# A change to a kernel

A Trainium2 kernel in raw Bass. Each change is traced through the code before it is run; then its result is given, and at the end why.

## The inputs

From the reference program:

~~~python
D_MODEL = 1024
BATCH = 1
SEQ = 512
DEPTH = 2
CHUNK = 64
Q_BLOCK = 128
RMS_EPS = 1e-6
ROPE_THETA = 500000.0
MLA_ROPE_THETA = 10000.0
MACARON_WEIGHT = 0.5
N_MOD = 9
D_FF = 2816
FOX_HEADS = 8
FOX_HD = 64
FOX_GATE_BIAS = 3.0
DSA_HEADS = 8
DSA_HD = 64
DSA_ROT = DSA_HD // 4
IDX_HEADS = 4
IDX_HD = 64
IDX_ROT = IDX_HD // 4
DSA_TOPK_MAX = 256
MLA_HEADS = 8
MLA_NOPE = 128
MLA_ROPE = 64
MLA_V = 128
MLA_Q_LORA = 384
MLA_KV_LORA = 256
MLA_DOWN = MLA_Q_LORA + MLA_KV_LORA + MLA_ROPE
HYB_SIZES = (FOX_HEADS * FOX_HD, FOX_HEADS * FOX_HD, FOX_HEADS * FOX_HD, FOX_HEADS,
             DSA_HEADS * DSA_HD, DSA_HEADS * DSA_HD, DSA_HEADS * DSA_HD,
             IDX_HEADS * IDX_HD, IDX_HEADS, IDX_HD)
HYB_IN = sum(HYB_SIZES)
HYB_OUT = FOX_HEADS * FOX_HD + DSA_HEADS * DSA_HD
N_EVEN = (DEPTH + 1) // 2
N_ODD = DEPTH // 2
D_FF_2 = 4 * D_MODEL
EPS = 1e-6
NEG_BIG = -1e30
M_HEADS = 4
M_DIM = D_MODEL // 16
M_WIDTH = M_HEADS * M_DIM
M_CONV = 4
M_CHUNK = 128
def setup_inputs(seed=0):
    out = dict(first_inputs(seed))
    for name, value in second_inputs(seed + 1).items():
        if name != "x":
            out[name + "_2"] = value
    return out
def setup_inputs(seed=0):
    import zlib
    import numpy as np
    out = dict(_drawn_inputs(seed))
    spreads = {}
    factors = {'norm_g': 5.083,
     'fox_b_f': 3.504,
     'mla_q_norm': 8.0,
     'mla_kv_norm': 8.0,
     'mlstm_norm_g_2': 8.0,
     'diff_q_norm_g_2': 7.515,
     'diff_k_norm_g_2': 7.57,
     'diff_subln_g_2': 4.37,
     'hgrn_lb_param_2': 3.283,
     'hgrn_norm_g_2': 8.0}
    for name, (base, spread) in spreads.items():
        noise = np.random.default_rng([zlib.crc32(name.encode()), seed]).standard_normal(out[name].shape)
        drawn = base * np.exp(spread * noise) if base else spread * noise
        out[name] = __import__('jax').numpy.asarray(drawn.astype(out[name].dtype))
    for name, factor in factors.items():
        out[name] = (out[name] * factor).astype(out[name].dtype)
    return out
~~~

## The kernel

This version passes the check below. Parts that the changes do not touch are left out, as marked.

~~~python
import math
from contextlib import ExitStack
import numpy as np
import concourse.bass as bass
from concourse import mybir
F32 = mybir.dt.float32
F32R = mybir.dt.float32r
I32 = mybir.dt.int32
U32 = mybir.dt.uint32
ALU = mybir.AluOpType
ACT = mybir.ActivationFunctionType
AX = mybir.AxisListType
P = 128
T = 512
NB = T // P
D = 1024
DC = D // P
# ... lines 18 to 21 left out
DEPTH = 2
# ... lines 23 to 31 left out
DIFF_H = 4
RING = 4
# ... lines 34 to 46 left out
COFF2, NCONST2 = _offsets(CONSTS2)
# ... lines 48 to 59 left out
        for ch, per in chains:
# ... lines 61 to 74 left out
        self.it, self.per, self.base = None, 0, 0
    def enter(self, per):
        self.base, self.per = self.n, per
# ... lines 78 to 80 left out
        self.it = None
# ... lines 82 to 85 left out
class Place:
# ... lines 87 to 91 left out
        self.norm = self.sq = self.silu = self.tu = self.ur = 0
        self.rope = self.unit = self.prob = self.head = 0
        self.seen = {}
    def got(self, name, n=1):
        self.seen[name] = self.seen.get(name, 0) + n
        self.eng.wait_ge(self.sems(name), self.seen[name])
    def passed(self, name, n=1):
        self.seen[name] = self.seen.get(name, 0) + n
    def groups_taken(self):
        if self.group:
            self.eng.wait_ge(self.sems("lin_taken0"), (self.group + 1) // 2)
        if self.group > 1:
            self.eng.wait_ge(self.sems("lin_taken1"), self.group // 2)
    def chunk_final(self, c, per):
        g = self.group - DC // per + c // per
        if self.group:
            self.eng.wait_ge(self.sems(f"lin_taken{g % 2}"), g // 2 + 1)
# ... lines 109 to 112 left out
XQ, XK, XO, AQ, AK, HQ, HF, HG, GI, GF, XV, AV, HV, SP = 0, 2, 4, 6, 10, 14, 16, 18, 20, 21, 22, 24, 28, 30
def build(nc, x, small, consts, consts2, pos, adab, w, out):
    with ExitStack() as ctx:
        sems = {}
        def s(name):
            if name not in sems:
                sems[name] = ctx.enter_context(nc.semaphore(name))
            return sems[name]
# ... lines 121 to 130 left out
        big = sb("big", [P, 32, T])
        wk = sb("wk", [P, 6, T])
        tabs = sb("tabs", [P, 4, T])
        ring = sb("ring", [P, RING, SLAB])
        S = sb("S", [P, 2, T])
        E = sb("E", [P, 4, T])
# ... lines 137 to 146 left out
        rt = sb("rt", [P, T])
        rstd = sb("rstd", [P, T])
        sq = sb("sq", [P, 2, T])
        st = sb("st", [P, 64])
# ... lines 151 to 159 left out
        posi = big[:, 24, :].bitcast(I32)
        sqa = wk[:, 3, :]
        tmpf = tmp[:, :, :].rearrange("p a b -> p (a b)")
        cst2 = ada_in[:, :, :].rearrange("p a b -> p (a b)")
# ... lines 164 to 175 stand in the diff
            return sm[:, SOFF[name][0] + a:SOFF[name][0] + a + n]
        def blk(b):
            return slice(b * P, (b + 1) * P)
# ... lines 179 to 185 left out
        xv, av, hv = vals(XV, 256), vals(AV, T), vals(HV, 256)
# ... lines 187 to 210 left out
        def _(sp):
# ... lines 212 to 215 left out
            def load_ada(a, it):
                if a >= 2:
                    sp.wait_ge(s("ada_summed"), at(a - 1, it, RING))
                src = w["ada"][a] if isinstance(it, int) else w["ada"][it * RING + a]
# ... lines 220 to 223 left out
            for name, n, width, _, _ in ORDER:
                n_ada = beside(pl, name)
                if name == consts2_at:
                    sp.wait_ge(s("ada_summed"), N_ADA)
                    sp.dma_start(cst2[:, 0:NCONST2], consts2).then_inc(s("const2_in"), 16)
                def load(k, it):
# ... lines 230 to 232 left out
                    src = w[name][k] if isinstance(it, int) else w[name][it * RING + k]
                    sp.dma_start(ring[:, slab % RING, 0:width], src).then_inc(s(f"w_in{slab % RING}"), 16)
# ... lines 235 to 244 left out
        def _(pe):
            pl = Place(pe, s)
            def mm(o, lhsT, rhs, start=True, stop=True):
                return pe.matmul(o, lhsT=lhsT, rhs=rhs, start=start, stop=stop)
            def ada_sum(a, it):
                pe.wait_ge(s("ada_summed"), at(a + 1, it, RING))
# ... lines 251 to 257 stand in the diff
                def products(o, c, n_c, a, b):
                    passes = ((a[0], b[0]), (a[0], b[1]), (a[1], b[0])) if cut else ((a, b),)
                    for i, (x_, y_) in enumerate(passes):
                        last = mm(o, x_, y_, start=c == 0 and i == 0, stop=c == n_c - 1 and i == len(passes) - 1)
                    return last
                def body(k, it):
# ... lines 264 to 273 left out
                    def weights(cols):
# ... lines 275 to 280 left out
                    elif kind == "fm":
                        for c in range(width // 256):
                            for f in range(2):
                                last = products(LP[p][:, f, :], c, width // 256,
                                                weights(slice(c * 256 + f * P, c * 256 + f * P + P)), src(c))
                    else:
                        for b in range(NB):
                            for c in range(width // 256):
# ... lines 289 to 294 stand in the diff
                pl.slab += n
                pl.group += n
                pl.ada += n_ada
                pl.cut += n if cut else 0
            def square_sum(n, weights):
                if pl.norm:
                    pe.wait_ge(s("rt_ready"), pl.norm)
                for c in range(n):
                    pe.wait_ge(s("sq_ready"), pl.sq + c + 1)
                    mm(XB[0][:, :], weights, sq[:, c % 2, :], start=c == 0, stop=c == n - 1)\
                        .then_inc(s("sq_used"), 1)
# ... lines 306 to 312 stand in the diff
                    pl.sq += 1
                    pl.norm += 1
            def total_sum():
                if pl.norm:
                    pe.wait_ge(s("rt_ready"), pl.norm)
                pl.got("squares_summed")
                mm(XB[0][:, :], cc("ones"), sqa).then_inc(s("total_ready"), 1)
                pl.norm += 1
            def norm(high):
# ... lines 322 to 324 left out
                used = set()
                def src(c):
# ... lines 327 to 331 left out
            def hidden_src(n, per=1):
                first, high, low = pl.low, big_r[:, 0:n, :], big_r[:, n:2 * n, :]
                pl.low += n // per
                used = set()
                def src(c):
                    if c // per not in used:
                        used.add(c // per)
                        pe.wait_ge(s("h_cut"), first + c // per + 1)
                    return high[:, c, :], low[:, c, :]
                return src
            def ffn(up, down):
                src = norm(u_hi1)
                linear(up + "a", "fm", src)
                linear(down + "a", "down", hidden_src(FC // 2))
                linear(up + "b", "fm", src)
# ... lines 347 to 354 stand in the diff
                pl.rope += len(chunks)
            def attention(heads, score, val, hd, maps=1):
                per = P // hd
# ... lines 358 to 362 left out
                for n in range(n_units + 3):
                    if n < n_units:
                        hh, qb = divmod(n, NB)
                        for m in range(maps):
# ... lines 367 to 369 left out
                            score(hh, m, qb, XB[k % 2]).then_inc(s("scores_done"), 1)
                    if 0 <= n - 2 < n_units:
# ... lines 372 to 376 left out
                        src = wk[:, 4 + k % 2, :] if maps == 2 else E[:, k % 4, :]
# ... lines 378 to 406 left out
            src = norm(u_hi1)
# ... lines 408 to 413 left out
            def fox_score(hh, _, qb, bank):
                W = (qb + 1) * P
# ... lines 416 to 448 left out
            def mla_score(hh, _, qb, bank):
                W = (qb + 1) * P
# ... lines 451 to 455 left out
            linear("mlao", "fm", lambda c: u[:, c, :])
            ffn("gu11", "dn11")
            pe.wait_ge(s("const2_in"), 16)
            total_sum()
# ... lines 460 to 469 stand in the diff
                attention(DIFF_H, diff_score, lambda hh, b: av[:, b, blk(hh)], P, maps=2)
                square_sums(DIFF_H, cc("ones"))
                pl.got("gates_rows")
                for b in range(NB):
                    last = mm(XB[3][:, 4 * b:4 * b + 4], gate_row(slice(0, 4), 3)[:, blk(b)], cc("ident")[0:4, 0:4])
                last.then_inc(s("a_cols"), 1)
                pl.got("conv_silu", 4)
                u0 = l * 4 * NB
# ... lines 478 to 485 left out
                for n in range(4 * NB + 1):
                    hh, b = divmod(n, NB)
                    if n < 4 * NB:
                        if b == 0:
                            if l * 4 + hh:
                                pe.wait_ge(s("g_taken"), l * 4 + hh)
                            mm(XB[0][:, :], cc("ident")[0:4, hh:hh + 1].to_broadcast([4, P]),
                               gate_row(slice(0, 4), 5)).then_inc(s("g_ready"), 1)
                        if u0 + n >= 2:
                            pe.wait_ge(s("ms_ready"), u0 + n - 1)
                        mm(XB[1 + n % 2][:, 0:T - b * P], big[half(hh), XK + hh // 2, blk(b)],
                           big[half(hh), XQ + hh // 2, b * P:T]).then_inc(s("mqk_done"), 1)
                    if n:
                        weighted(n - 1)
                pl.got("em_rows")
# ... lines 501 to 507 stand in the diff
                    for step in range(10):
                        pl.got("z_ready")
                        for j in range(2):
# ... lines 511 to 542 left out
                src = norm(u_hi2)
# ... lines 544 to 547 left out
        def _(act):
            pl = Place(act, s)
            def f(o, i, fn, **kw):
                return act.activation(o, i, fn, **kw)
            def rms(srcs, size):
                for c, src in enumerate(srcs):
                    if pl.sq + c >= 2:
                        act.wait_ge(s("sq_used"), pl.sq + c - 1)
                    f(sq[:, c % 2, :], src, ACT.Square).then_inc(s("sq_ready"), 1)
                pl.sq += len(srcs)
                act.wait_ge(s("sq_used"), pl.sq)
                if pl.norm:
# ... lines 560 to 580 stand in the diff
                act.wait_ge(s(f"w_in{slot}"), at(16 * (slab // RING + 1), it, 16))
                if q >= 2:
                    act.wait_ge(s("lin_done"), at(CUT_SLABS[q - 2][0] + 1, it, RING))
                f(w_hi[:, q % 2, 0:width], ring[:, slot, 0:width], ACT.Copy).then_inc(s("w_high"), 1)
            def layer(name, take=None, last=False):
                n = WIDTH[name][0]
                def body(k, it):
                    if take:
                        take(k, it)
                    high(pl.cut + k + 2, it)
                slab_loop(act, n - 2, body)
                for k in (n - 2, n - 1):
                    if take:
                        take(k, 0)
                    if not last:
                        high(pl.cut + k + 2)
                pl.slab += n
                pl.group += n
                pl.cut += n
            def high_input(dst, shift=None):
                for c in range(DC + 1):
                    if c < DC:
                        act.wait_ge(s("u_scaled"), pl.tu + c + 1)
                        if shift is not None:
                            f(u[:, c, :], u[:, c, :], ACT.Identity, bias=mod[:, shift + c:shift + c + 1])\
                                .then_inc(s("u_shifted"), 1)
                    if c:
                        if shift is not None:
# ... lines 609 to 622 stand in the diff
                pl.passed("sq_added", DC - 1)
                pl.got("total_ready")
                if pl.norm:
                    act.wait_ge(s("rstd_ready"), pl.norm)
                f(rt[:, :], XB[0][:, :], ACT.Sqrt, scale=1.0 / D, bias=cc("eps")).then_inc(s("rt_ready"), 1)
                pl.norm += 1
# ... lines 629 to 632 left out
            def ffn(l, j, up, down, per=1):
                first = up == "gu00"
                cut_at = () if first else (4, 6) if per == 2 else (7,)
# ... lines 636 to 639 left out
                for part in "ab":
                    g0, s0 = pl.group, pl.slab
                    def silu(k, it):
                        act.wait_ge(s("lin_done"), at(s0 + k + 1, it, RING))
                        p = (g0 + k) % 2
# ... lines 645 to 654 stand in the diff
                u0, p0 = pl.unit, pl.prob
                for n in range(n_units + 2):
                    if n < n_units:
                        W = (n % NB + 1) * P
                        for m in range(maps):
                            k = u0 + n * maps + m
                            act.wait_ge(s("smax_done"), k + 1)
                            if maps == 2:
                                if p0 + n >= 2:
                                    act.wait_ge(s("probs_done"), p0 + n - 1)
                            elif p0 + n >= 4:
                                act.wait_ge(s("transposed"), p0 + n - 3)
                            e = (2 * (p0 + n) + m) % 4 if maps == 2 else (p0 + n) % 4
                            f(E[:, e, 0:W], S[:, k % 2, 0:W], ACT.Exp, scale=scale, bias=stat[:, k % 4, 0:1],
                              accum_out=stat[:, k % 4, 1:2]).then_inc(s("exp_done"), 1)
                    if n >= 2:
                        k = p0 + n - 2
                        W = ((n - 2) % NB + 1) * P
                        act.wait_ge(s("transposed"), k + 1)
                        if k >= 2:
                            act.wait_ge(s("pv_done"), k - 1)
                        f(ET[:, k % 2, 0:W], XB[2 + k % 2][:, 0:W], ACT.Copy).then_inc(s("pt_done"), 1)
                pl.unit += n_units * maps
# ... lines 678 to 683 stand in the diff
            high(pl.cut + 1)
            layer("hyb")
            layer("hybv", last=True)
            def log_sigmoid_parts(row):
                pl.got("gate_abs")
                r = slice(0, row)
                f(gate_row(r, 2), gate_row(r, 2), ACT.Exp, scale=-1.0).then_inc(s("scalar_chain"), 1)
                pl.got("scalar_chain")
                f(gate_row(r, 2), gate_row(r, 2), ACT.Ln, bias=1.0).then_inc(s("gate_ln"), 1)
            log_sigmoid_parts(8)
            for n in range(3 * IDX_H):
# ... lines 695 to 697 left out
                W = (n // IDX_H + 2) * P
                f(S[:, n % 2, 0:W], XB[n % 2][:, 0:W], ACT.Relu, scale=0.125).then_inc(s("idx_relu"), 1)
# ... lines 700 to 713 left out
            skip("mlav")
            attention(MLA_H, 192.0 ** -0.5, P)
            skip("mlao")
# ... lines 717 to 746 stand in the diff
                    bias = tokw[:, 4 * b + hh:4 * b + hh + 1]
                    last = f(E[:, n % 4, 0:P], wk[:, 2 + n % 2, 0:P], ACT.Exp, bias=bias)
                    if b < NB - 1:
                        last = f(E[:, n % 4, P:T - b * P], wk[:, hh % 2, (b + 1) * P:T], ACT.Exp, bias=bias)
# ... lines 751 to 754 left out
                for cp in range(2):
                    f(big[:, HQ + cp, :], big[:, HQ + cp, :], ACT.Silu)
                    f(big[:, HG + cp, :], big[:, HG + cp, :], ACT.Silu)
                    f(wk[:, 4, :], big[:, HF + cp, :], ACT.Sigmoid, scale=-1.0).then_inc(s("scalar_chain"), 1)
# ... lines 759 to 762 left out
                    for step in range(1, 10):
# ... lines 764 to 766 left out
                        f(S[:, step % 2, :], wk[:, step % 2, :], ACT.Exp).then_inc(s("ex_ready"), 1)
# ... lines 768 to 783 left out
        def _(gp):
# ... lines 785 to 790 left out
            def layer(name, take=None, last=False):
                n = WIDTH[name][0]
                def body(k, it):
                    if take:
                        take(k, it)
                    rest(pl.cut + k + 2, it)
                slab_loop(gp, n - 2, body)
                for k in (n - 2, n - 1):
                    if take:
                        take(k, 0)
                    if not last:
                        rest(pl.cut + k + 2)
                pl.group += n
                pl.cut += n
            def skip(*names):
                pl.group += sum(WIDTH[x_][0] for x_ in names)
            def low_hidden(n, per):
                g0, first = pl.group, pl.low
                pl.low += n // per
                def take(k, it):
                    p = (g0 + k) % 2
                    gp.wait_ge(s("h_high"), at(first + k + 1, it, RING))
                    a = k * per
                    hi, lo = (slice(c, c + per) if isinstance(it, int) else bass.ds(it * per * RING + c, per)
                              for c in (a, n + a))
                    src = tmp[:, p, (2 - per) * T:2 * T].rearrange("p (a b) -> p a b", a=per)
                    gp.tensor_tensor(big_r[:, lo, :], src, big_r[:, hi, :].bitcast(F32), ALU.subtract)\
                        .then_inc(s("h_cut"), 1)
# ... lines 819 to 845 left out
            def turn(chunks, t):
                for i, c in enumerate(chunks):
                    k = pl.rope + i
                    if k >= 2:
                        gp.wait_ge(s("rope_done"), k - 1)
                    gp.wait_ge(s("rot_done"), k + 1)
                    gp.tensor_tensor(S[:, k % 2, :], big[:, c, :], t, ALU.mult).then_inc(s("rope_cos"), 1)
                pl.rope += len(chunks)
# ... lines 854 to 898 left out
        def _(dve):
            pl = Place(dve, s)
            link = Chain(dve, s("vector_chain"))
            tt, ts, stt = dve.tensor_tensor, dve.tensor_scalar, dve.scalar_tensor_tensor
            def ada_acc_(a, it):
# ... lines 904 to 906 left out
                for c in range(1, DC):
                    ins = stt(ada_acc[:, :], wv[:, c * 256:(c + 1) * 256], csil[:, c:c + 1], ada_acc[:, :],
# ... lines 909 to 922 left out
            def take(name, body):
                n = WIDTH[name][0]
                n_ada = beside(pl, name)
                def one(k, it):
                    dve.wait_ge(s("lin_done"), at(pl.slab + k + 1, it, RING))
                    body(k, it, (pl.group + k) % 2)
                    if n_ada == n or k < n_ada:
                        ada_take(UP0 + pl.ada + k, it)
                        a = UP0 + 1 + pl.ada + k
                        if a < N_ADA or not isinstance(it, int):
                            ada_acc_(a, it)
                slab_loop(dve, n, one, chains=[(link, DC - 1)] if n_ada == n else (),
                          peel=4 if pl.slab == 0 else n_ada if 0 < n_ada < n else None)
                pl.slab += n
                pl.group += n
                pl.ada += n_ada
# ... lines 939 to 941 left out
            def root(i=0):
                dve.wait_ge(s("rt_ready"), pl.norm + 1)
                pl.norm += 1
                dve.reciprocal(rstds[i % 2], rts[i % 2]).then_inc(s("rstd_ready"), 1)
                dve.wait_ge(s("rstd_ready"), pl.norm)
            def scale_in(dst, gains):
                root()
                for c in range(DC):
                    stt(dst[:, c, :], h[:, c, :], gains[:, c:c + 1], rstd[:, :], ALU.mult, ALU.mult)\
                        .then_inc(s("u_scaled"), 1)
# ... lines 952 to 964 left out
            def cut_hidden(k, it, p, first, per, product):
# ... lines 966 to 970 left out
                ts(big_r[:, dyn(big, k, it, per, per), :], o, 1.0, None, ALU.mult).then_inc(s("h_high"), 1)
            def hidden(k, it, p):
# ... lines 973 to 986 stand in the diff
                    link(ts(wk[:, 1, :], wk[:, 0, :], cc(freq), None, ALU.mult))
                    link(ts(wk[:, 2, :], wk[:, 1, :], 1 / (2 * math.pi), 0.25 * quarter, ALU.mult, ALU.add))
                    link(ts(wk[:, 2, :], wk[:, 2, :], MAGIC, None, ALU.add))
                    link(ts(wk[:, 2, :], wk[:, 2, :], MAGIC, None, ALU.subtract))
                    link(stt(wk[:, 1, :], wk[:, 2, :], -C1, wk[:, 1, :], ALU.mult, ALU.add))
                    link(stt(wk[:, 1, :], wk[:, 2, :], -C2, wk[:, 1, :], ALU.mult, ALU.add))
                    link(stt(wk[:, 1, :], wk[:, 2, :], -C3, wk[:, 1, :], ALU.mult, ALU.add))
# ... lines 994 to 999 stand in the diff
                    ada_acc_(UP0, 0)
                def add(k, it, p):
                    at_ = dyn(h, k, it, 1, 1)
                    o, g = h[:, at_, :], gate[:, at_]
                    stt(o, LP[p][:, 0:1, :], g, o, ALU.mult, ALU.add).then_inc(s(f"lin_taken{p}"), 1)
                for part in "ab":
                    take(up + part, hidden)
                    pl.silu += FC // 2
# ... lines 1008 to 1015 stand in the diff
            def residual(l, j, name):
                mod_gate(l, j, 1.0)
                def add(k, it, p):
                    for i in range(2):
                        c = 2 * k + i
                        ins = stt(h[:, c, :], LP[p][:, i, :], gate[:, c:c + 1], h[:, c, :], ALU.mult, ALU.add)
                    ins.then_inc(s(f"lin_taken{p}"), 1)
# ... lines 1023 to 1029 left out
            def tokens(dsts):
                def body(k, it, p):
                    ts(dsts[k], LPF[p].rearrange("p (t c) -> p t c", c=256), 1.0, None, ALU.mult)\
                        .then_inc(s(f"lin_taken{p}"), 1)
                return body
            def turn(chunks, t):
                for i, c in enumerate(chunks):
                    k = pl.rope + i
                    dve.wait_ge(s("rot_done"), k + 1)
                    link(tt(wk[:, k % 2, :], t, XB[1 + k % 2][:, :], ALU.mult))
                    dve.wait_ge(s("rope_cos"), k + 1)
                    tt(big[:, c, :], wk[:, k % 2, :], S[:, k % 2, :], ALU.add).then_inc(s("rope_done"), 1)
                pl.rope += len(chunks)
                dve.wait_ge(s("rope_done"), pl.rope)
            def attention(heads, scale, hd, mask, dst, maps=1, lam=None, beside=None):
                per = P // hd
# ... lines 1046 to 1050 left out
                for n in range(n_units + 3):
                    if n < n_units:
                        qb = n % NB
                        W = (qb + 1) * P
# ... lines 1055 to 1064 left out
                    if 1 <= n <= n_units:
                        i = n - 1
                        W = (i % NB + 1) * P
# ... lines 1068 to 1090 left out
            def log_sigmoid(src, rows, bias):
                link(ts(gate_row(rows, 0), src, bias, None, ALU.add))
                link(ts(gate_row(rows, 1), gate_row(rows, 0), 0.0, None, ALU.min))
                stt(gate_row(rows, 2), gate_row(rows, 0), -1.0, gate_row(rows, 0), ALU.mult, ALU.max).then_inc(s("gate_abs"), 1)
                pl.got("gate_ln")
                link(tt(gate_row(rows, 0), gate_row(rows, 1), gate_row(rows, 2), ALU.subtract))
            dve.wait_ge(s("const_in"), 80)
# ... lines 1098 to 1103 stand in the diff
            take("hyb", plain(0))
            take("hybv", tokens([fv[:, :, 0:256], fv[:, :, 256:512], dv[:, :, 0:256], dv[:, :, 256:512]]))
            turn(list(range(DQ, DQ + 8)) + [IQ, IQ + 1, IK], tabs[:, 0, :])
# ... lines 1107 to 1111 left out
            ts(gate_row(r8, 0), gate_row(r8, 1), -8.0, None, ALU.mult).then_inc(s("cum_ready"), 1)
            pl.got("iw_raw")
            link(ts(tokw[:, :], XB[3][:, 0:16], 0.5, None, ALU.mult))
            def causal(qb, W):
# ... lines 1116 to 1120 left out
            for qb in range(1, NB):
                W, sc = (qb + 1) * P, scores(qb)
                for i in range(IDX_H):
# ... lines 1124 to 1126 left out
                    if i == 0:
                        ins = ts(sc, S[:, n % 2, 0:W], iwc, None, ALU.mult)
                    else:
                        ins = stt(sc, S[:, n % 2, 0:W], iwc, sc, ALU.mult, ALU.add)
# ... lines 1131 to 1133 left out
            def select(r):
# ... lines 1135 to 1137 left out
                src = work if i else sc
# ... lines 1139 to 1163 left out
            for c0, n, name in ((CQ, 3, "q_norm"), (CKV, 2, "kv_norm")):
                root()
                for c in range(n):
                    ins = stt(big[:, c0 + c, :], big[:, c0 + c, :], sp_(name, c), rstd[:, :], ALU.mult, ALU.mult)
                ins.then_inc(s("latent_ready"), 1)
                pl.got("latent_ready")
            take("mlaq", plain(QN))
            take("mlak", plain(KN))
            take("mlav", tokens(mv))
            turn([KR] + list(range(QR, QR + 4)), tabs[:, 2, :])
# ... lines 1174 to 1236 stand in the diff
                link(dve.tensor_tensor_scan(gate_row(r4, 4), ones_row(r4), gate_row(r4, 0), 0.0,
                                            ALU.mult, ALU.add))
# ... lines 1239 to 1248 stand in the diff
                for n in range(4 * NB + 1):
                    if n < 4 * NB:
                        hh, b = divmod(n, NB)
                        if b == 0:
                            pl.got("g_ready")
                            dve.tensor_copy(wk[:, hh % 2, :], XB[0][:, :]).then_inc(s("g_taken"), 1)
# ... lines 1255 to 1257 left out
                    if n:
                        i = n - 1
                        hh, b = divmod(i, NB)
                        W = T - b * P
# ... lines 1262 to 1268 left out
                for cp in range(2):
                    pl.got("em_ready")
                    dve.tensor_copy(wk[:, 2, :], XB[3][:, :]).then_inc(s("em_taken"), 1)
# ... lines 1272 to 1280 left out
                for cp in range(2):
# ... lines 1282 to 1301 left out
                    for step in range(10):
                        if 1 <= step < 9:
                            exponents(step + 1)
                        for j in range(2):
# ... lines 1306 to 1311 left out
                            if step == 0:
                                ins = tt(ad, m, bk, ALU.mult)
                            elif step < 8:
                                ins = dve.copy_predicated(ad, m.bitcast(U32), bk)
                            elif step == 8:
                                dve.tensor_copy(tmp[:, j, 0:P], bank[:, 0:P])
                                ins = dve.tensor_copy(tmp[:, j, 640:768], bank[:, P:2 * P])
                            else:
                                ins = dve.tensor_copy(tmp[:, j, P:640], bank[:, :])
# ... lines 1321 to 1346 left out
def _const_table(lam):
# ... lines 1348 to 1387 left out
    inv = np.float32(500000.0) ** (-np.arange(half, dtype=np.float32) / half)
# ... lines 1389 to 1396 left out
    for cp in range(2):
# ... lines 1398 to 1409 left out
def kernel(**inp):
# ... lines 1411 to 1434 left out
    W = {"ada": np.concatenate([_fm(a["ada_w"][l]) for l in range(DEPTH)])}
# ... lines 1436 to 1464 left out
        for i, part in enumerate("ab"):
# ... lines 1466 to 1479 left out
        return nc.dram_tensor(name, arr.shape, mybir.dt.from_np(arr.dtype), kind="ExternalInput").ap()
# ... lines 1481 to 1486 left out
    got = r.results[0]["out"]
    return np.ascontiguousarray(got.transpose(1, 0, 2).reshape(D, T).T)[None]
~~~

## The check

Each version is built for the chip and then run in the instruction-level simulator with its race detector on. The run must end, and the outputs must be finite and agree with the reference within bounds. A version can fail by a data race, a semaphore race, a deadlock, NaN or inf, wrong values, a read of memory that it has not written, or a refusal by the build. The simulator fills memory that was never written with NaN and refuses most reads of bytes that still belong to an earlier tile.

## Change 1, to the kernel above

~~~diff
--- before.py
+++ after.py
@@ -164,12 +164,12 @@
         LP = [ctx.enter_context(nc.psum_tensor(f"LP{i}", [P, 2, T], F32)) for i in range(2)]
         XB = [ctx.enter_context(nc.psum_tensor(f"XB{i}", [P, T], F32)) for i in range(4)]
         LPF = [t[:, :, :].rearrange("p a b -> p (a b)") for t in LP]
-        rts, rstds = [rt[:, :], wk[:, 4, :]], [rstd[:, :], wk[:, 5, :]]
+        rts, rstds = [rt[:, :], cst2[:, NCONST2:NCONST2 + T]], [rstd[:, :], cst2[:, NCONST2 + T:NCONST2 + 2 * T]]
         def cc(name, a=0, n=None):
             t, (o, wd) = (cst, COFF[name]) if name in COFF else (cst2, COFF2[name])
             return t[:, o + a:o + (wd if n is None else a + n)]
         def gate_row(rows, i):
-            return tmpf[rows, i * T:(i + 1) * T] if i < 4 else tabs[rows, i - 4, :]
+            return tmpf[rows, i * T:(i + 1) * T] if i < 4 else tabs[rows, i - 2, :]
         def ones_row(rows, n=T):
             return cc("ones", 0, 1)[rows, :].to_broadcast([rows.stop - rows.start, n])
         def sp_(name, a=0, n=1):
@@ -251,7 +251,7 @@
                 for f in range(2):
                     last = mm(XB[3][:, f:f + 1], ada_acc[:, f * P:(f + 1) * P], cc("ones", 0, 1))
                 last.then_inc(s("ada_col"), 1)
-            def linear(name, kind, src):
+            def linear(name, kind, src, after=None):
                 n, width, _ = WIDTH[name]
                 n_ada = beside(pl, name)
                 cut = name in CUT
@@ -289,6 +289,8 @@
                                 last = products(LPF[p][:, b * 256:(b + 1) * 256], c, width // 256,
                                                 tokens_of(c, b), weights(slice(c * 256, (c + 1) * 256)))
                     last.then_inc(s("lin_done"), 1)
+                    if after:
+                        after(k)
                     if n_ada == n or k < n_ada:
                         ada_sum(UP0 + pl.ada + k, it)
                 slab_loop(pe, n, body, peel=4 if pl.slab == 0 else n_ada if 0 < n_ada < n else None)
@@ -306,7 +308,7 @@
                 pl.sq += n
                 pl.norm += 1
             def square_sums(n, weights):
-                for i in range(n):
+                for i in range(n) if isinstance(n, int) else n:
                     pe.wait_ge(s("rt_ready"), pl.norm - (i > 0))
                     pe.wait_ge(s("sq_ready"), pl.sq + 1)
                     mm(XB[i % 2][:, :], weights, sq[:, i % 2, :]).then_inc(s("sq_used"), 1)
@@ -347,8 +349,10 @@
                 if up == "gu10":
                     ada_sum(N_ADA - 1, 0)
                 linear(down + "b", "down", hidden_src(FC // 2))
-            def rotate(chunks, weights):
+            def rotate(chunks, weights, ready=None):
                 for i, c in enumerate(chunks):
+                    if ready:
+                        pl.got(ready)
                     if pl.rope + i >= 2:
                         pe.wait_ge(s("rope_done"), pl.rope + i - 1)
                     mm(XB[1 + (pl.rope + i) % 2][:, :], weights, big[:, c, :]).then_inc(s("rot_done"), 1)
@@ -460,10 +464,10 @@
             for l in range(DEPTH):
                 src = norm(u_hi2)
                 linear(f"in{l}", "fm", src)
-                linear(f"inv{l}", "tm", src)
-                square_sums(8, cc("blk64"))
-                pl.got("qk_normed", 8)
-                rotate(range(AQ, AQ + 8), cc("rot16"))
+                linear(f"inv{l}", "tm", src,
+                       after=lambda k: square_sums(range(2 * k, 2 * k + 2), cc("blk64")))
+                pe.wait_ge(s("rt_ready"), pl.norm)
+                rotate(range(AQ, AQ + 8), cc("rot16"), "qk_normed")
                 def diff_score(hh, m, qb, bank):
                     return mm(bank[:, 0:(qb + 1) * P], big[half(m), AQ + hh, blk(qb)],
                               big[half(m), AK + hh, 0:(qb + 1) * P])
@@ -501,7 +505,7 @@
                 for cp in range(2):
                     if cp:
                         pl.got("em_taken")
-                    mm(XB[3][:, :], cc("sel4", cp * P, P)[0:4, :], gate_row(slice(0, 4), 6)).then_inc(s("em_ready"), 1)
+                    mm(XB[3][:, :], cc("sel4", cp * P, P)[0:4, :], gate_row(slice(0, 4), 1)).then_inc(s("em_ready"), 1)
                     square_sum(1, cc("blk64"))
                 pl.got("em_taken")
                 for cp in range(2):
@@ -560,21 +564,24 @@
                     act.wait_ge(s("rstd_ready"), pl.norm)
                 f(rt[:, :], XB[0][:, :], ACT.Sqrt, scale=1.0 / size, bias=cc("eps")).then_inc(s("rt_ready"), 1)
                 pl.norm += 1
+            def square_one(i, src):
+                if pl.sq >= 2:
+                    act.wait_ge(s("sq_used"), pl.sq - 1)
+                f(sq[:, i % 2, :], src, ACT.Square).then_inc(s("sq_ready"), 1)
+                pl.sq += 1
+            def root_one(i, used, size):
+                act.wait_ge(s("sq_used"), used)
+                act.wait_ge(s("rstd_ready"), pl.norm - (i > 0))
+                f(rts[i % 2], XB[i % 2][:, :], ACT.Sqrt, scale=1.0 / size, bias=cc("eps"))\
+                    .then_inc(s("rt_ready"), 1)
+                pl.norm += 1
             def rms_each(srcs, size):
-                n = len(srcs)
+                n, sq0 = len(srcs), pl.sq
                 for i in range(n + 1):
                     if i < n:
-                        if pl.sq + i >= 2:
-                            act.wait_ge(s("sq_used"), pl.sq + i - 1)
-                        f(sq[:, i % 2, :], srcs[i], ACT.Square).then_inc(s("sq_ready"), 1)
+                        square_one(i, srcs[i])
                     if i:
-                        j = i - 1
-                        act.wait_ge(s("sq_used"), pl.sq + j + 1)
-                        act.wait_ge(s("rstd_ready"), pl.norm - (j > 0))
-                        f(rts[j % 2], XB[j % 2][:, :], ACT.Sqrt, scale=1.0 / size, bias=cc("eps"))\
-                            .then_inc(s("rt_ready"), 1)
-                        pl.norm += 1
-                pl.sq += n
+                        root_one(i - 1, sq0 + i, size)
             def high(q, it=0):
                 slab, width = CUT_SLABS[q]
                 slot = slab % RING
@@ -609,14 +616,17 @@
                             pl.got("u_shifted")
                         f(dst[:, c - 1, :], u[:, c - 1, :], ACT.Copy).then_inc(s("u_high"), 1)
                 pl.tu += DC
-            def hrms(per=1, cut_at=(7,)):
+            def hrms(per=1, cut_at=(7,), normed=False):
                 if pl.norm:
                     act.wait_ge(s("total_ready"), pl.seen.get("total_ready", 0))
                 for c in range(DC):
                     for j, chunk in enumerate(cut_at):
                         if chunk == c:
                             high(pl.cut + j)
-                    pl.chunk_final(c, per)
+                    if normed:
+                        act.wait_ge(s("u_scaled"), pl.tu - DC + c + 1)
+                    else:
+                        pl.chunk_final(c, per)
                     if c >= 3:
                         act.wait_ge(s("sq_added"), pl.seen.get("sq_added", 0) + c - 2)
                     f(sq[:, c % 2, :] if c else sqa, h[:, c, :], ACT.Square).then_inc(s("h_squared"), 1)
@@ -645,10 +655,11 @@
                         f(tmp[:, p, 0:T], LP[p][:, 0, :], ACT.Silu).then_inc(s("silu_done"), 1)
                     layer(up + part, silu)
                     pl.low += FC // 2
-                    if up + part == "gu00b":
-                        for i in range(4):
-                            pl.got("ang_ready")
-                            f(tabs[:, i, :], wk[:, 4 + i % 2, :], ACT.Sin).then_inc(s("tab_ready"), 1)
+                    if up + part == "gu11a":
+                        pl.got("lb_shifted")
+                        f(st[:, 22:26], st[:, 18:22], ACT.Exp).then_inc(s("lb_exp"), 1)
+                        pl.got("lam_dots")
+                        f(st[:, 46:50], st[:, 42:46], ACT.Exp).then_inc(s("lam_exp"), 1)
                     layer(down + part, last=part == "b")
             def attention(heads, scale, hd, maps=1):
                 n_units = heads * NB
@@ -678,6 +689,9 @@
                 pl.prob += n_units
             act.wait_ge(s("const_in"), 80)
             f(csil[:, :], sp_("cond", 0, DC), ACT.Silu).then_inc(s("cond_ready"), 1)
+            for i in range(4):
+                pl.got("ang_ready")
+                f(tabs[:, i, :], wk[:, 4 + i % 2, :], ACT.Sin).then_inc(s("tab_ready"), 1)
             ffn(0, 0, "gu00", "dn00")
             hrms()
             high_input(u_hi1, (3 * 1) * DC)
@@ -717,30 +731,38 @@
             ffn(1, 2, "gu11", "dn11", 2)
             hrms()
             pl.tu += DC
-            act.wait_ge(s("u_scaled"), 7 * DC)
-            pl.got("lb_shifted")
-            f(st[:, 22:26], st[:, 18:22], ACT.Exp).then_inc(s("lb_exp"), 1)
-            pl.got("lam_dots")
-            f(st[:, 46:50], st[:, 42:46], ACT.Exp).then_inc(s("lam_exp"), 1)
             for l in range(DEPTH):
-                hrms(cut_at=(7,) if l else ())
+                if l:
+                    hrms()
+                else:
+                    hrms(cut_at=(), normed=True)
                 high_input(u_hi2)
                 high(pl.cut + 1)
                 layer(f"in{l}")
-                layer(f"inv{l}", last=True)
+                log_sigmoid_parts(4)
                 pl.groups_taken()
-                rms_each([big[:, AQ + c, :] for c in range(8)], 64)
+                sq0 = pl.sq
+                for i in range(2):
+                    square_one(i, big[:, AQ + i, :])
+                def roots_and_conv(k):
+                    for i in (2 * k, 2 * k + 1):
+                        root_one(i, sq0 + i + 1, 64)
+                    pl.got("conv_raw")
+                    f(big[:, XQ + k, :], big[:, SP + k % 2, :], ACT.Silu).then_inc(s("conv_silu"), 1)
+                def beside_values(k, it):
+                    if k:
+                        roots_and_conv(k - 1)
+                        for i in (2 * k, 2 * k + 1):
+                            square_one(i, big[:, AQ + i, :])
+                layer(f"inv{l}", beside_values, last=True)
+                roots_and_conv(3)
                 attention(DIFF_H, 0.125, P, maps=2)
                 act.wait_ge(s("o_taken"), 4 + 4 + 8 + 4 * (l + 1))
                 rms_each([u[:, 2 + c, :] for c in range(DIFF_H)], P)
-                for c in range(4):
-                    pl.got("conv_raw")
-                    f(big[:, XQ + c, :], wk[:, c % 2, :], ACT.Silu).then_inc(s("conv_silu"), 1)
                 for c in range(2):
                     f(big[:, XO + c, :], big[:, XO + c, :], ACT.Sigmoid).then_inc(s("o_sigmoid"), 1)
-                log_sigmoid_parts(4)
                 pl.got("em_log")
-                f(gate_row(slice(0, 4), 6), gate_row(slice(0, 4), 6), ACT.Exp, scale=-1.0).then_inc(s("em_rows"), 1)
+                f(gate_row(slice(0, 4), 1), gate_row(slice(0, 4), 1), ACT.Exp, scale=-1.0).then_inc(s("em_rows"), 1)
                 for n in range(4 * NB):
                     hh, b = divmod(n, NB)
                     pl.got("g_diag")
@@ -973,14 +995,15 @@
                 dve.wait_ge(s("silu_done"), at(pl.silu + k + 1, it, RING))
                 cut_hidden(k, it, p, pl.low, 1, lambda o:
                            tt(o, tmp[:, p, 0:T].unsqueeze(1), LP[p][:, 1:2, :], ALU.mult))
-            def position_tables():
+            def position_table(i):
                 C1 = 6.28125
                 C2 = float(np.float32(2 * math.pi - C1).view(np.int32) & ~0xfff and
                            (np.array(2 * math.pi - C1, np.float32).view(np.int32) & np.int32(~0xfff)).view(np.float32))
                 C3 = 2 * math.pi - C1 - C2
                 MAGIC = 1.5 * 2 ** 23
-                link(dve.tensor_copy(wk[:, 0, :], posi))
-                for i, (freq, quarter) in enumerate((("invf16", 0), ("invf16", 1), ("invf64", 0), ("invf64", 1))):
+                if i == 0:
+                    link(dve.tensor_copy(wk[:, 0, :], posi))
+                for freq, quarter in ((("invf16", 0), ("invf16", 1), ("invf64", 0), ("invf64", 1))[i],):
                     o = 4 + i % 2
                     if i >= 2:
                         dve.wait_ge(s("tab_ready"), i - 1)
@@ -994,6 +1017,34 @@
                     link(ts(wk[:, 1, :], wk[:, 1, :], math.pi / 2 * quarter, -3.1415925, ALU.add, ALU.max))
                     ts(wk[:, o, :], wk[:, 1, :], 3.1415925, None, ALU.min).then_inc(s("ang_ready"), 1)
                     dve.wait_ge(s("ang_ready"), i + 1)
+            def second_block_constants():
+                dve.wait_ge(s("const2_in"), 16)
+                lb = sp_("lb", 0, 4)
+                link(tt(st[:, 16:18], lb[:, 0:2], lb[:, 2:4], ALU.max))
+                for l in range(DEPTH):
+                    ins = tt(st[:, 18 + 2 * l:20 + 2 * l], lb[:, 2 * l:2 * l + 2], st[:, 16:18], ALU.subtract)
+                ins.then_inc(s("lb_shifted"), 1)
+                pl.got("lb_exp")
+                link(tt(st[:, 26:28], st[:, 22:24], st[:, 24:26], ALU.add))
+                link(dve.reciprocal(st[:, 28:30], st[:, 26:28]))
+                for l in range(DEPTH):
+                    link(tt(st[:, 30 + 2 * l:32 + 2 * l], st[:, 22 + 2 * l:24 + 2 * l], st[:, 28:30], ALU.mult))
+                link(tt(st[:, 34:36], st[:, 30:32], st[:, 30:32], ALU.subtract))
+                link(tt(st[:, 36:38], st[:, 30:32], st[:, 32:34], ALU.add))
+                link(tt(st[:, 36:38], st[:, 36:38], st[:, 30:32], ALU.subtract))
+                link(ts(st[:, 38:42], st[:, 34:38], -1.0, 1.0, ALU.mult, ALU.add))
+                for l in range(DEPTH):
+                    for i in range(2):
+                        a = l * 256 + 128 * i
+                        link(dve.tensor_tensor_reduce(
+                            out=rt[:, 0:64], in0=cc("lam", a, 64), in1=cc("lam", a + 64, 64), scale=1.0,
+                            scalar=0.0, op0=ALU.mult, op1=ALU.add, accum_out=st[:, 42 + 2 * l + i:43 + 2 * l + i]))
+                dve.nop().then_inc(s("lam_dots"), 1)
+                pl.got("lam_exp")
+                for l in range(DEPTH):
+                    init = 0.8 - 0.6 * math.exp(-0.3 * l)
+                    link(tt(st[:, 50 + l:51 + l], st[:, 47 + 2 * l:48 + 2 * l], st[:, 46 + 2 * l:47 + 2 * l], ALU.subtract))
+                    link(ts(st[:, 50 + l:51 + l], st[:, 50 + l:51 + l], -init, None, ALU.add))
             def ffn(l, j, up, down):
                 mod_in(l, j)
                 if up == "gu00":
@@ -1008,8 +1059,8 @@
                     pl.low += FC // 2
                     if up + part == "gu10b":
                         ada_take(N_ADA - 1, 0)
-                    if up + part == "gu00b":
-                        position_tables()
+                    if up + part == "gu11a":
+                        second_block_constants()
                     if part == "a":
                         mod_gate(l, j, 0.5)
                     take(down + part, add)
@@ -1098,6 +1149,8 @@
             dve.wait_ge(s("cond_ready"), 1)
             for a in range(UP0):
                 ada_take(a, 0)
+                if a < 4:
+                    position_table(a)
             ffn(0, 0, "gu00", "dn00")
             pl.got("tab_ready", 4)
             mod_in(0, 1)
@@ -1174,63 +1227,13 @@
             attention(MLA_H, 192.0 ** -0.5, P, chunked, 0)
             residual(1, 1, "mlao")
             ffn(1, 2, "gu11", "dn11")
-            dve.wait_ge(s("const2_in"), 16)
             scale_in(h, sp_("final_g", 0, DC))
             dve.wait_ge(s("u_scaled"), pl.tu)
-            lb = sp_("lb", 0, 4)
-            link(tt(st[:, 16:18], lb[:, 0:2], lb[:, 2:4], ALU.max))
-            for l in range(DEPTH):
-                ins = tt(st[:, 18 + 2 * l:20 + 2 * l], lb[:, 2 * l:2 * l + 2], st[:, 16:18], ALU.subtract)
-            ins.then_inc(s("lb_shifted"), 1)
-            pl.got("lb_exp")
-            link(tt(st[:, 26:28], st[:, 22:24], st[:, 24:26], ALU.add))
-            link(dve.reciprocal(st[:, 28:30], st[:, 26:28]))
-            for l in range(DEPTH):
-                link(tt(st[:, 30 + 2 * l:32 + 2 * l], st[:, 22 + 2 * l:24 + 2 * l], st[:, 28:30], ALU.mult))
-            link(tt(st[:, 34:36], st[:, 30:32], st[:, 30:32], ALU.subtract))
-            link(tt(st[:, 36:38], st[:, 30:32], st[:, 32:34], ALU.add))
-            link(tt(st[:, 36:38], st[:, 36:38], st[:, 30:32], ALU.subtract))
-            link(ts(st[:, 38:42], st[:, 34:38], -1.0, 1.0, ALU.mult, ALU.add))
-            for l in range(DEPTH):
-                for i in range(2):
-                    a = l * 256 + 128 * i
-                    link(dve.tensor_tensor_reduce(
-                        out=wk[:, 0, 0:64], in0=cc("lam", a, 64), in1=cc("lam", a + 64, 64), scale=1.0,
-                        scalar=0.0, op0=ALU.mult, op1=ALU.add, accum_out=st[:, 42 + 2 * l + i:43 + 2 * l + i]))
-            dve.nop().then_inc(s("lam_dots"), 1)
-            pl.got("lam_exp")
-            for l in range(DEPTH):
-                init = 0.8 - 0.6 * math.exp(-0.3 * l)
-                link(tt(st[:, 50 + l:51 + l], st[:, 47 + 2 * l:48 + 2 * l], st[:, 46 + 2 * l:47 + 2 * l], ALU.subtract))
-                link(ts(st[:, 50 + l:51 + l], st[:, 50 + l:51 + l], -init, None, ALU.add))
             for l in range(DEPTH):
                 init = 0.8 - 0.6 * math.exp(-0.3 * l)
                 scale_in(u, sp_("norm1", l * DC, DC))
                 take(f"in{l}", plain(0))
-                take(f"inv{l}", tokens([xv[:, :, :], av[:, :, 0:256], av[:, :, 256:512], hv[:, :, :]]))
-                for i in range(8):
-                    root(i)
-                    stt(big[:, AQ + i, :], big[:, AQ + i, :], sp_("qn" if i < 4 else "kn", l), rstds[i % 2],
-                        ALU.mult, ALU.mult).then_inc(s("qk_normed"), 1)
-                    pl.got("qk_normed")
-                turn(range(AQ, AQ + 8), cc("diff_sin"))
-                attention(DIFF_H, 0.125, P, causal, 2, maps=2, lam=st[:, 50 + l:51 + l])
-                link(ts(st[:, 52:53], sp_("subln", l), 1.0 - init, None, ALU.mult))
-                for c in range(DIFF_H):
-                    root(c)
-                    link(stt(u[:, 2 + c, :], u[:, 2 + c, :], st[:, 52:53], rstds[c % 2], ALU.mult, ALU.mult))
-                for c in range(4):
-                    if c >= 2:
-                        pl.got("conv_silu")
-                    y, xx = wk[:, c % 2, :], big[:, XQ + c, :]
-                    tap = [sp_("conv", (l * 4 + c) * 4 + i) for i in range(4)]
-                    link(ts(y, xx, tap[3], None, ALU.mult))
-                    for d in (1, 2, 3):
-                        ins = stt(y[:, d:T], xx[:, 0:T - d], tap[3 - d], y[:, d:T], ALU.mult, ALU.add)
-                        if d < 3:
-                            link(ins)
-                    ins.then_inc(s("conv_raw"), 1)
-                pl.got("conv_silu", 2)
+                pl.groups_taken()
                 r4 = slice(0, 4)
                 log_sigmoid(big[0:4, GF, :], r4, sp_("gateb", 2 * l + 1)[0:4, :])
                 link(ts(gate_row(r4, 1), big[0:4, GI, :], sp_("gateb", 2 * l)[0:4, :], None, ALU.add))
@@ -1239,10 +1242,42 @@
                 link(tt(gate_row(r4, 3), gate_row(r4, 1), gate_row(r4, 4), ALU.subtract))
                 link(dve.tensor_tensor_scan(gate_row(r4, 2), gate_row(r4, 3), gate_row(r4, 3), 0.0,
                                             ALU.max, ALU.max))
-                link(tt(gate_row(r4, 6), gate_row(r4, 2), gate_row(r4, 4), ALU.add))
+                link(tt(gate_row(r4, 1), gate_row(r4, 2), gate_row(r4, 4), ALU.add))
                 dve.nop().then_inc(s("em_log"), 1)
                 link(ts(gate_row(r4, 5), gate_row(r4, 2), -1.0, None, ALU.mult))
                 dve.nop().then_inc(s("gates_rows"), 1)
+                def conv(c):
+                    if c >= 2:
+                        pl.got("conv_silu")
+                    y, xx = big[:, SP + c % 2, :], big[:, XQ + c, :]
+                    tap = [sp_("conv", (l * 4 + c) * 4 + i) for i in range(4)]
+                    link(ts(y, xx, tap[3], None, ALU.mult))
+                    for d in (1, 2, 3):
+                        ins = stt(y[:, d:T], xx[:, 0:T - d], tap[3 - d], y[:, d:T], ALU.mult, ALU.add)
+                        if d < 3:
+                            link(ins)
+                    ins.then_inc(s("conv_raw"), 1)
+                def norm_qk(i):
+                    root(i)
+                    stt(big[:, AQ + i, :], big[:, AQ + i, :], sp_("qn" if i < 4 else "kn", l), rstds[i % 2],
+                        ALU.mult, ALU.mult).then_inc(s("qk_normed"), 1)
+                    pl.got("qk_normed")
+                values = tokens([xv[:, :, :], av[:, :, 0:256], av[:, :, 256:512], hv[:, :, :]])
+                def values_and_others(k, it, p):
+                    values(k, it, p)
+                    conv(k)
+                    for i in range(2 * k - 2, 2 * k) if k else ():
+                        norm_qk(i)
+                take(f"inv{l}", values_and_others)
+                norm_qk(6)
+                norm_qk(7)
+                turn(range(AQ, AQ + 8), cc("diff_sin"))
+                attention(DIFF_H, 0.125, P, causal, 2, maps=2, lam=st[:, 50 + l:51 + l])
+                link(ts(st[:, 52:53], sp_("subln", l), 1.0 - init, None, ALU.mult))
+                for c in range(DIFF_H):
+                    root(c)
+                    link(stt(u[:, 2 + c, :], u[:, 2 + c, :], st[:, 52:53], rstds[c % 2], ALU.mult, ALU.mult))
+                pl.got("conv_silu", 2)
                 pl.got("a_cols")
                 link(dve.tensor_copy(tokw[:, :], XB[3][:, 0:16]))
                 u0 = l * 4 * NB
~~~

### Trace

1. The diff, in order.
- `rts[1]`, `rstds[1]` move from `wk` 4, 5 to the tail of `cst2`. `gate_row` 4, 5 map to `tabs` 2, 3.
- PE: `linear` gains `after`; `square_sums` accepts a range; `rotate` takes `qk_normed` one at a time; the square sums stand beside `inv{l}`; em row 6 becomes row 1.
- ACT: `square_one`/`root_one` split from `rms_each`; `hrms(normed=True)`; Sin tables move to the start; lb/lam Exp move into `gu11a`; log-sigmoid moves before `inv`; roots and conv Silu stand beside `inv`.
- DVE: `position_table(i)` runs in the first ada loop; `second_block_constants` in `gu11a`, with scratch in `rt`; gates before `inv`; conv through `big` 30, 31 and the norms inside `inv`.

2. Sum and root protocol. Let N be `pl.norm` and Q be `pl.sq` before layer l's eight norms. ACT `square_one(0)` waits `sq_used` >= Q-1, the second Q, as the old `pl.sq + i - 1` did. In `rms_each`, `root_one(i - 1, sq0 + i, size)` gives the old `pl.sq + j + 1`. The `inv` path gives `sq0 + i + 1`, the same count. PE `after(0)` covers i=0, 1: both need `rt_ready` >= N. `after(1)` covers i=2, 3: N+1 and N+2, so `XB[0]` and `XB[1]` have been read by roots 0 and 1. `after(3)` ends with i=7 at N+6. Counts agree.

3. Can the interleaving lock? `values_and_others` names four destinations, so n=4.
- ACT k=0 issues only the high cut of slab 2, after lin_done of slab 0. PE needed only squares 0, 1, issued earlier.
- ACT k=1: roots 0, 1 need `rstd_ready` N, already there; conv_raw 1 comes from DVE k=0; then squares 2, 3 and the high cut of slab 3, which needs lin_done of slab 1. PE reaches that after sums 0, 1.
- DVE k=1: values, conv(1) without a wait, norms 0 and 1 from those roots.
- ACT k=2: roots 2, 3 need `rstd_ready` N+1, N+2, from DVE k=1. DVE k=2: conv(2) needs Silu 0 from ACT k=1, then norms 2, 3.
- ACT k=3: roots 4, 5 need N+3, N+4 from DVE k=2; conv_raw 3 is from conv(2), before those norms.
- DVE k=3: conv(3) needs Silu 1, issued in ACT k=2; norms 4, 5 follow. The tail `roots_and_conv(3)` needs PE `after(3)`, `rstd_ready` N+5, N+6, and conv(3).

DVE then takes norms 6, 7. Every wait points backwards.

4. Is `big[:, SP + c % 2, :]` reused too early? conv(2) takes one `conv_silu`, so slot 30 was read; conv(3) takes the second, for slot 31. The later `pl.got("conv_silu", 2)` makes four, so layer 1 starts with both slots read by Silu. `hv` at chunk 28 with 4*256 columns ends at 29, and `big` has 32 chunks. conv reads `XQ + c`, written on the same engine by `take(in)`. The Trainium skill says a DVE DRAIN does not make read-after-write safe, so the wait matters. The added DVE `pl.groups_taken()` supplies it, and also covers `GF` and `GI`.

5. Do PE's rotations meet a bank still being read? They use `XB[1]` and `XB[2]`. `pe.wait_ge(s("rt_ready"), pl.norm)` covers Sqrt 7 on `XB[1]`. Each rotation takes one more `qk_normed`, eight per layer, matching eight increments. GpSimd multiplies only after `rot_done`, hence after the norm.

6. Gate rows. Row 1 is read by the linked row 3 subtraction before `tt(gate_row(r4, 1), ...)` overwrites it; ACT exponentiates it after `em_log`, PE reads it after `em_rows`. Rows 2, 3, 5 are not disturbed. The rows now live through diff attention in `tmp` and `tabs` 2, 3; its body is partly left out, and no printed line of it writes these. ACT's `log_sigmoid_parts(4)` follows `layer(in)` just as DVE's `log_sigmoid` follows `take(in)`: gate_abs and gate_ln pair without a cycle. `tabs` 2, 3 served the MLA rope; DVE waited on `rope_cos` and `rope_done` long before.

7. Scratch at the tail of `cst2`. `rts[1]` is first written by root 1, read by reciprocal after `rt_ready`. Root 3 waits `rstd_ready` N+2, after that read. The constants' DMA stops at `NCONST2` and follows the last ada sum, so neither it nor ada loads touch the tail later. Sizes of `ada_in` and `NCONST2` are in left-out lines. The printed moves all leave `wk` and `tabs` 0, 1 free while `inv` runs; DVE `turn` writes `wk` only after the last lin_done of `inv`.

8. Position tables. `posi` arrives under `const_in` 80, awaited by DVE before the loop. `position_table(2)` waits `tab_ready` 1 and (3) waits 2, protecting `wk` 4 and 5 from reuse. Each final write is awaited through `ang_ready`, so `wk` 1 and 2 are ordered too. ACT now stands at four Sin before its first squares. Would PE need those squares before its ada sums? DVE's takes need PE's ada sums; PE's opening lines are left out. The printed DVE order has all ada takes before the first norm. `UP0` must be at least 4; shift and scale of one norm are 2*1024/256 = 8 slabs, so four trips exist.

9. Constants in `gu11a`. DVE waits `const2_in` before reading `lam`. The load waits only for `N_ADA` sums, finished in `gu10b`, but `consts2_at` is defined in left-out lines, so its position is not settled. ACT reaches `lb_shifted`, `lam_dots` after its `gu11a` silus, DVE after its `gu11a` takes; DVE waits for both Exp results. `rt[:, 0:64]` was last read by an awaited reciprocal; ACT's next Sqrt into `rt` comes after `lam_dots`. The four reductions are linked, and so is the last write before the nop, so a sequencer increment is sound.

10. Early `hrms`. The removed wait was `u_scaled` >= 7*DC. The new one is `pl.tu - DC + c + 1`, with `pl.tu` just raised to 7*DC: 49 for c=0, 56 for c=7. Each h chunk is squared after its in-place scaling, which itself followed the residual adds. `sqa` reuse is held by the `total_ready` wait, the other squares by `sq_added`; `rt` by `rstd_ready`.

11. Weighing. No printed line gives a cycle, an unordered pair or a wrong count. The riskiest new access is DVE's conv read and ACT's Silu write of `XQ + c` beside `inv`; `groups_taken`, `conv_raw` and `conv_silu` close it. Remaining doubt lies in left-out PE start lines, `consts2_at` and the attention's scratch. The forecast is a pass.

Verdict before the run: it passes the check (chance of passing: 77 in 100).

### Result

The version failed with a data race.

~~~text
PsumBankConflict: PSUM bank conflict (core 0): Activation READ(XB0) and the earlier PE WRITE(XB0) both use PSUM bank 4, partitions 0-31, and nothing orders them: the earlier instruction is PE instruction #9606 and engine Activation is only synchronized with PE instructions through #9600.
Prior Instruction I-10157 :  PE Matmult wait:S[conv_silu]>=4 out=[dt.float32@XB0_set:[[512, 128], [1, 512]]] in=[dt.float32@tabs_53_set+1536:[[2048, 4], [1, 512]], dt.float32@cst_60_set:[[1923, 4], [0, 128]]] start_tensor_calc=True stop_tensor_calc=True tile_size=(32, 128) tile_position=(0, 0)  update:S[g_ready]++1
Current Instruction I-15883 : ACT Activation wait:S[rstd_ready]>=19 out=[dt.float32@rt_67_set:[[512, 128], [1, 512]]] in=[dt.float32@XB0_set:[[512, 128], [1, 512]], dt.float32@cst_60_set+1922:[[1923, 128], [1, 1]], 0.0078125, 0] func=ActivationFunctionType.Sqrt  update:S[rt_ready]++1
~~~

## Trying a fix

The message names ACT's Sqrt into `rt`, scale 1/128, reading `XB0` after `rstd_ready` >= 19: root 2 of `rms_each([u[:, 2 + c, :] ...], P)` in layer 0. The earlier PE write is the matmul that raises `g_ready`, after `conv_silu` >= 4. With N norms before, `square_sums(DIFF_H, cc("ones"))` ends waiting for `rt_ready` N+2, so roots 2 on `XB[0]` and 3 on `XB[1]` are unknown to PE. Formerly the four conv Silus followed `rms_each` on ACT, so `pl.got("conv_silu", 4)` covered both; change 1 moved them beside `inv{l}`. PE needs `rt_ready` at `pl.norm`. Waiting just before the matmuls also covers the first `mqk_done` write to `XB[1]` against root 3, and leaves the `XB[3]` columns free to go first.

~~~diff
--- before.py
+++ after.py
@@ -479,4 +479,5 @@
                 last.then_inc(s("a_cols"), 1)
                 pl.got("conv_silu", 4)
+                pe.wait_ge(s("rt_ready"), pl.norm)
                 u0 = l * 4 * NB
                 def weighted(n):
~~~

After four sums `pl.norm` is N+4, exactly what root 3 raises, so both banks have been read before PE writes them. Roots 2 and 3 wait only for sums already issued and for DVE reciprocals that need nothing later from PE, so no cycle arises. The count is read, not advanced, and later sums keep theirs. Remaining doubt: the code after this point, with em row 1 in `tmp`, rests partly on left-out lines. Chance of passing: 77 in 100.

The patched version passed the check.

The run confirms that the wait at `pl.norm` orders the bank reuse and that no further fault stopped the check; the patched version was not run on a chip. It cures the fault. The first `XB[0]` write needs only root 2, so its overlap with root 3 is given up, although the first `mqk_done` write to `XB[1]` needs root 3 anyway.

## Why change 1 failed

The Trainium skill's PSUM page decides the case: two engines on one bank and quadrant must be kept apart, and a real overlap raises an error and returns wrong reads. Before the change `gates_rows` held PE back too, since DVE made the gate rows after its four `root(c)`. Without overlap, a Sqrt that came after the PE write would still read gate values in place of the sum. A chip run could be harmed (not run).

The trace in hindsight. No step checked the PE writes to `XB[0]` and `XB[1]` after `square_sums(DIFF_H, cc("ones"))`; step 6 went there only for the gate rows. Step 2 recounted the wait `pl.norm - (i > 0)` for the eight norms only. Step 5 found why `pe.wait_ge(s("rt_ready"), pl.norm)` was needed before the rotations, but did not ask the same of the second caller. Step 4 counted `conv_silu` to four as protection for the conv slots, without noting that PE's `pl.got("conv_silu", 4)` also held back the `XB[0]` write.

Step 11's "No printed line gives a cycle, an unordered pair or a wrong count" is false: the first `g_ready` matmul and root 2 are an unordered pair. Step 8's "all ada takes before the first norm" is false too: the first loop makes only the first `UP0` of them, and `ada_take(N_ADA - 1, 0)` stands in `gu10b`; the fault does not turn on it. The counts 49 and 56 in step 10 hold.

To carry over. When a change moves a semaphore's producers earlier, list each remaining wait on that semaphore and check what else it ordered, here the reuse of a PSUM bank by the next PE write. Do this for every caller of a helper whose last reads end without a wait.
